# Starting credits on the handshake semaphores of the modulation, dense SwiGLU and expert loops, and a pool-issued credit for the expert output row buffer

A Trainium2 kernel in raw Bass, reviewed for correctness before it was run.

## The reference

~~~python
import jax, jax.numpy as jnp
from jax import lax
import numpy as np
D_MODEL = 1024
BATCH = 1
SEQ = 512
DEPTH = 2
D_LRU = D_MODEL // 2
D_SC = D_MODEL - D_LRU
D_MIX = D_LRU + D_SC
LRU_HEADS = 8
LRU_HEAD_DIM = D_LRU // LRU_HEADS
SC_GROUPS = 8
LRU_CONV = 4
SC_CONV = 3
LRU_C = 8.0
D_IN = 2 * D_LRU + 3 * D_SC
D_FF = 2816
N_EXPERTS = 8
TOP_K = 2
D_FF_EXPERT = 1408
N_DENSE = (DEPTH + 1) // 2
N_MOE = DEPTH // 2
EPS = 1e-6
kernel_name = "hymba_rglru_shortconv_moe_adaln"
def rms_norm(x, g):
    xf = x.astype(jnp.float32)
    y = xf * lax.rsqrt(jnp.mean(xf * xf, axis=-1, keepdims=True) + EPS)
    return (y * g.astype(jnp.float32)).astype(x.dtype)
def group_rms_norm(y, g, n_groups):
    b, s, ch = y.shape
    yf = y.astype(jnp.float32).reshape(b, s, n_groups, ch // n_groups)
    yf = yf * lax.rsqrt(jnp.mean(yf * yf, axis=-1, keepdims=True) + EPS)
    return (yf.reshape(b, s, ch) * g.astype(jnp.float32)).astype(y.dtype)
def causal_depthwise_conv(x, w):
    k, ch = w.shape
    return lax.conv_general_dilated(
        x, w[:, None, :].astype(x.dtype), window_strides=(1,), padding=[(k - 1, 0)],
        dimension_numbers=("NWC", "WIO", "NWC"), feature_group_count=ch)
def adaln(c, w_mod, b_mod):
    m = jax.nn.silu(c) @ w_mod + b_mod
    shift, scale, gate = jnp.split(m, 3, axis=-1)
    return shift[:, None, :], scale[:, None, :], gate[:, None, :]
def rg_lru(x, w_a, b_a, w_i, b_i, lam):
    b, s, _ = x.shape
    xh = x.reshape(b, s, LRU_HEADS, LRU_HEAD_DIM)
    r = jax.nn.sigmoid(jnp.einsum("bshi,hij->bshj", xh, w_a) + b_a).reshape(b, s, D_LRU)
    i = jax.nn.sigmoid(jnp.einsum("bshi,hij->bshj", xh, w_i) + b_i).reshape(b, s, D_LRU)
    log_a = -LRU_C * r.astype(jnp.float32) * jax.nn.softplus(-lam.astype(jnp.float32))
    a = jnp.exp(log_a)
    u = jnp.sqrt(-jnp.expm1(2.0 * log_a)) * (i * x).astype(jnp.float32)
    def combine(left, right):
        a1, b1 = left
        a2, b2 = right
        return a1 * a2, a2 * b1 + b2
    _, h = lax.associative_scan(combine, (a, u), axis=1)
    return h.astype(x.dtype)
def hybrid_mixer(h, w_in, lru_conv_w, lru_conv_b, lru_wa, lru_ba, lru_wi, lru_bi, lru_lambda,
                 sc_conv_w, gn_lru, gn_sc, w_out):
    u = h @ w_in
    x_lru, g_lru, b_sc, c_sc, x_sc = jnp.split(
        u, [D_LRU, 2 * D_LRU, 2 * D_LRU + D_SC, 2 * D_LRU + 2 * D_SC], axis=-1)
    xc = causal_depthwise_conv(x_lru, lru_conv_w) + lru_conv_b
    y_lru = jax.nn.gelu(g_lru) * rg_lru(xc, lru_wa, lru_ba, lru_wi, lru_bi, lru_lambda)
    y_sc = b_sc * causal_depthwise_conv(c_sc * x_sc, sc_conv_w)
    y = jnp.concatenate([group_rms_norm(y_lru, gn_lru, LRU_HEADS),
                         group_rms_norm(y_sc, gn_sc, SC_GROUPS)], axis=-1)
    return y @ w_out
def swiglu(h, w1, w3, w2):
    return (jax.nn.silu(h @ w1) * (h @ w3)) @ w2
def moe_swiglu(h, w_router, b_router, w1, w3, w2):
    b, s, d = h.shape
    t = h.reshape(b * s, d)
    logits = t.astype(jnp.float32) @ w_router.astype(jnp.float32) + b_router.astype(jnp.float32)
    vals, idx = lax.top_k(logits, TOP_K)
    wts = jax.nn.softmax(vals, axis=-1)
    combine = jnp.sum(jax.nn.one_hot(idx, N_EXPERTS, dtype=jnp.float32) * wts[..., None],
                      axis=1).astype(h.dtype)
    out = jnp.zeros_like(t)
    for e in range(N_EXPERTS):
        out = out + combine[:, e:e + 1] * swiglu(t, w1[e], w3[e], w2[e])
    return out.reshape(b, s, d)
def setup_inputs(seed: int = 0) -> dict:
    key = jax.random.key(seed)
    ks = iter(jax.random.split(key, 40))
    f32 = jnp.float32
    def nrm(shape, scale):
        return jax.random.normal(next(ks), shape, f32) * scale
    def gain(shape):
        return 1.0 + nrm(shape, 0.02)
    x = nrm((BATCH, SEQ, D_MODEL), 1.0)
    c = nrm((BATCH, D_MODEL), 1.0)
    mix_norm = gain((DEPTH, D_MODEL))
    mix_mod_w = nrm((DEPTH, D_MODEL, 3 * D_MODEL), 0.5 * D_MODEL ** -0.5)
    mix_mod_b = nrm((DEPTH, 3 * D_MODEL), 0.02)
    w_in = nrm((DEPTH, D_MODEL, D_IN), D_MODEL ** -0.5)
    lru_conv_w = nrm((DEPTH, LRU_CONV, D_LRU), LRU_CONV ** -0.5)
    lru_conv_b = nrm((DEPTH, D_LRU), 0.02)
    lru_wa = nrm((DEPTH, LRU_HEADS, LRU_HEAD_DIM, LRU_HEAD_DIM), LRU_HEAD_DIM ** -0.5)
    lru_ba = nrm((DEPTH, LRU_HEADS, LRU_HEAD_DIM), 0.02)
    lru_wi = nrm((DEPTH, LRU_HEADS, LRU_HEAD_DIM, LRU_HEAD_DIM), LRU_HEAD_DIM ** -0.5)
    lru_bi = nrm((DEPTH, LRU_HEADS, LRU_HEAD_DIM), 0.02)
    a_c = jax.random.uniform(next(ks), (DEPTH, D_LRU), f32, 0.9, 0.999)
    a_base = a_c ** (1.0 / LRU_C)
    lru_lambda = jnp.log(a_base) - jnp.log1p(-a_base)
    sc_conv_w = nrm((DEPTH, SC_CONV, D_SC), SC_CONV ** -0.5)
    gn_lru = gain((DEPTH, D_LRU))
    gn_sc = gain((DEPTH, D_SC))
    w_out = nrm((DEPTH, D_MIX, D_MODEL), D_MIX ** -0.5)
    ffn_norm = gain((DEPTH, D_MODEL))
    ffn_mod_w = nrm((DEPTH, D_MODEL, 3 * D_MODEL), 0.5 * D_MODEL ** -0.5)
    ffn_mod_b = nrm((DEPTH, 3 * D_MODEL), 0.02)
    dense_w1 = nrm((N_DENSE, D_MODEL, D_FF), D_MODEL ** -0.5)
    dense_w3 = nrm((N_DENSE, D_MODEL, D_FF), D_MODEL ** -0.5)
    dense_w2 = nrm((N_DENSE, D_FF, D_MODEL), D_FF ** -0.5)
    router_w = nrm((N_MOE, D_MODEL, N_EXPERTS), D_MODEL ** -0.5)
    router_b = nrm((N_MOE, N_EXPERTS), 0.01)
    exp_w1 = nrm((N_MOE, N_EXPERTS, D_MODEL, D_FF_EXPERT), D_MODEL ** -0.5)
    exp_w3 = nrm((N_MOE, N_EXPERTS, D_MODEL, D_FF_EXPERT), D_MODEL ** -0.5)
    exp_w2 = nrm((N_MOE, N_EXPERTS, D_FF_EXPERT, D_MODEL), D_FF_EXPERT ** -0.5)
    final_norm = gain((D_MODEL,))
    return {"x": x, "c": c, "mix_norm": mix_norm, "mix_mod_w": mix_mod_w, "mix_mod_b": mix_mod_b,
            "w_in": w_in, "lru_conv_w": lru_conv_w, "lru_conv_b": lru_conv_b,
            "lru_wa": lru_wa, "lru_ba": lru_ba, "lru_wi": lru_wi, "lru_bi": lru_bi,
            "lru_lambda": lru_lambda, "sc_conv_w": sc_conv_w, "gn_lru": gn_lru, "gn_sc": gn_sc,
            "w_out": w_out, "ffn_norm": ffn_norm, "ffn_mod_w": ffn_mod_w, "ffn_mod_b": ffn_mod_b,
            "dense_w1": dense_w1, "dense_w3": dense_w3, "dense_w2": dense_w2,
            "router_w": router_w, "router_b": router_b,
            "exp_w1": exp_w1, "exp_w3": exp_w3, "exp_w2": exp_w2, "final_norm": final_norm}
def reference(x, c, mix_norm, mix_mod_w, mix_mod_b, w_in, lru_conv_w, lru_conv_b,
              lru_wa, lru_ba, lru_wi, lru_bi, lru_lambda, sc_conv_w, gn_lru, gn_sc, w_out,
              ffn_norm, ffn_mod_w, ffn_mod_b, dense_w1, dense_w3, dense_w2,
              router_w, router_b, exp_w1, exp_w3, exp_w2, final_norm):
    for l in range(DEPTH):
        shift, scale, gate = adaln(c, mix_mod_w[l], mix_mod_b[l])
        h = rms_norm(x, mix_norm[l]) * (1.0 + scale) + shift
        y = hybrid_mixer(h, w_in[l], lru_conv_w[l], lru_conv_b[l], lru_wa[l], lru_ba[l],
                         lru_wi[l], lru_bi[l], lru_lambda[l], sc_conv_w[l], gn_lru[l], gn_sc[l],
                         w_out[l])
        x = x + gate * y
        shift, scale, gate = adaln(c, ffn_mod_w[l], ffn_mod_b[l])
        h = rms_norm(x, ffn_norm[l]) * (1.0 + scale) + shift
        j = l // 2
        if l % 2 == 0:
            f = swiglu(h, dense_w1[j], dense_w3[j], dense_w2[j])
        else:
            f = moe_swiglu(h, router_w[j], router_b[j], exp_w1[j], exp_w3[j], exp_w2[j])
        x = x + gate * f
    return rms_norm(x, final_norm)
_drawn_inputs = setup_inputs
def setup_inputs(seed=0):
    import zlib
    import numpy as np
    out = dict(_drawn_inputs(seed))
    spreads = {}
    factors = {'mix_norm': 3.703,
     'lru_ba': 8.0,
     'lru_bi': 8.0,
     'gn_lru': 6.511,
     'gn_sc': 7.955,
     'ffn_norm': 3.774,
     'router_b': 7.021,
     'final_norm': 2.754}
    for name, (base, spread) in spreads.items():
        noise = np.random.default_rng([zlib.crc32(name.encode()), seed]).standard_normal(out[name].shape)
        drawn = base * np.exp(spread * noise) if base else spread * noise
        out[name] = __import__('jax').numpy.asarray(drawn.astype(out[name].dtype))
    for name, factor in factors.items():
        out[name] = (out[name] * factor).astype(out[name].dtype)
    return out
~~~

## The kernel before

This version passed the check below.

Parts that the change does not touch are left out, as marked.

~~~python
from contextlib import ExitStack
import concourse.bass as bass
from concourse import mybir
F32 = mybir.dt.float32
F32R = mybir.dt.float32r
I32 = mybir.dt.int32
U32 = mybir.dt.uint32
ALU = mybir.AluOpType
ACT = mybir.ActivationFunctionType
AX = mybir.AxisListType
P = 128
EPS = 1e-6
LRU_C = 8.0
def trunk_kernel(nc, x, c, mix_norm, mix_mod_w, mix_mod_b, w_in, lru_conv_w, lru_conv_b, lru_wa, lru_ba,
                 lru_wi, lru_bi, lru_lambda, sc_conv_w, gn_lru, gn_sc, w_out, ffn_norm, ffn_mod_w,
                 ffn_mod_b, dense_w1, dense_w3, dense_w2, router_w, router_b, exp_w1, exp_w3, exp_w2,
                 final_norm, out):
    _, T, D = x.shape
    DEPTH = w_in.shape[0]
    K = D // P
    TT = T // P
    DL = lru_conv_w.shape[2]
    J = DL // P
    LT, ST = lru_conv_w.shape[1], sc_conv_w.shape[1]
    HD = lru_wa.shape[2]
    FF = dense_w1.shape[2]
    FB = FF // P
    assert T == 512 and K == 8 and J == 4 and HD * 2 == P and DEPTH == 2 and FB == 22
    E = router_w.shape[2]
    FE = exp_w1.shape[3]
    FEB = FE // P
    EG = 4
    EC = FE // EG
    assert E == 8 and FE % P == 0 and FE % EG == 0 and EC <= 512 and D == 1024
    MAX_TILES = 2 * T // P + E - 1
    MIN_TILES = 2 * T // P
    MAX_TRIPS = 2 * T // (2 * P) + E - 1
    TR = MAX_TRIPS + 1
    W2_CUT = [0, 3, 6, 9, FEB]
    WHOLE = [0] + [(g + 1) * EC // P for g in range(EG)]
    EU = 2 * EG + len(W2_CUT) - 1
    EUF = max(K * EC, 3 * D)
    RAWS = 4
    assert EU % RAWS == 0 and EU % 2 == 0 and max(b - a for a, b in zip(WHOLE, WHOLE[1:])) * P <= 512
    UF = 2048
    WIN_U = w_in.shape[2] // (2 * P)
    WOUT_U = D // (2 * P)
    UP_U = FB
    DOWN_U = 2 * K
    U_WIN, U_WOUT = [0, 0], [0, 0]
    U_WOUT[0] = WIN_U
    U_UP = U_WOUT[0] + WOUT_U
    U_DOWN = U_UP + UP_U
    U_WIN[1] = U_DOWN + DOWN_U
    U_WOUT[1] = U_WIN[1] + WIN_U
    U_END = U_WOUT[1] + WOUT_U
    MC = 3 * P
    MG = 3 * D // MC
    KH = K // 2
    with ExitStack() as ctx:
        def sem(name):
            return ctx.enter_context(nc.semaphore(name))
# ... lines 63 to 78 left out
        R_CW, R_CB, R_BA, R_BI, R_LAM, R_SW, R_GL, R_GS, R_C, R_FN, R_END = (
# ... lines 80 to 115 left out
        XPW = LT - 1 + T
# ... lines 117 to 124 left out
        CXW = ST - 1 + T
# ... lines 126 to 131 left out
        ZT = 2 * KH * MC // D
        ZEROS = -(-(MAX_TILES + 1) // ZT) + -(-(MAX_TILES + 1 - MIN_TILES) // ZT)
# ... lines 134 to 163 left out
        h_sorted = nc.dram_tensor("h_sorted", ((MAX_TILES + 1) * P, D), F32)
        y_sorted = nc.dram_tensor("y_sorted", ((MAX_TILES + 1) * P, D), F32)
        banks = ctx.enter_context(nc.psum_tensor("banks", [P, 8, 512], F32))
        MODS_BANK = 7
        TOK_BANKS = (1, 2, 3, 7)
# ... lines 169 to 188 left out
        mod_step = sem("mod_step")
        mod_mm = sem("mod_mm")
        mods_ready = sem("mods_ready")
        x_upd = sem("x_upd")
# ... lines 193 to 217 left out
        silu_done = sem("silu_done")
        prod_done = sem("prod_done")
        ah_done = sem("ah_done")
        al_done = sem("al_done")
        out_stored = [sem("out_stored0"), sem("out_stored1")]
        rw_loaded = sem("rw_loaded")
# ... lines 224 to 242 left out
        e_lo_done = sem("e_lo_done")
        e_used = sem("e_used")
        e_silu_done = sem("e_silu_done")
        hid_done = sem("hid_done")
        at_turned = sem("at_turned")
        at_hi_done = sem("at_hi_done")
        at_lo_done = sem("at_lo_done")
        y_read = sem("y_read")
        y_stored = sem("y_stored")
        trips_over = sem("trips_over")
        diag_ready = sem("diag_ready")
        row_done = sem("row_done")
        row_ready = sem("row_ready")
        picked_in = [sem("picked_in0"), sem("picked_in1")]
        mix_done = sem("mix_done")
        xo_ready = sem("xo_ready")
        osum_ready = sem("osum_ready")
        oroot_ready = sem("oroot_ready")
        o_ready = sem("o_ready")
# ... lines 262 to 273 left out
        FH = FB // 2
        DOWN_F = FH * P
        def k_of(t, s, n=K):
            return t[:, s, 0:n * (UF // K if n == K else P)].rearrange("p (k n) -> p k n", k=n)
        def block_of(t, n):
            return t[:, bass.ds(n, 1), :].rearrange("p a t -> p (a t)")
# ... lines 280 to 352 left out
        def _(pool):
# ... lines 354 to 375 left out
            def mod_loads(m):
# ... lines 377 to 381 left out
                if m == 0:
                    for h in range(2):
                        load(0, h, None)
                with pool.Fori(0 if m else 1, MG) as g:
                    for h in range(2):
                        load(g, h, g * 8 + (8 * MG * m + 4 * h - 4))
            def gate_loads(l):
                if l:
                    pool.wait_ge(gemm_done, 2 * U_WIN[1])
                    pool.wait_ge(hl_done, K * 3)
                else:
                    pool.wait_ge(x_upd, K)
                nc.gpsimd.memset(gate_w[:], 0.0).then_inc(gw_zero, 1)
# ... lines 395 to 413 left out
            mod_loads(3)
            pool.wait_ge(mod_step, 8 * MG * 4)
            nc.gpsimd.memset(mod_buf[:], 0.0).then_inc(zeros_ready, 1)
            pool.wait_ge(zeros_ready, 1)
# ... lines 418 to 427 left out
                for which in range(2):
                    pool.indirect_dma_start(
                        out=h_sorted.ap(), out_offset=bass.IndirectOffsetOnAxis(ap=slots_i[:, which, a:a + 1], axis=0),
                        in_=h_tok[:, a, :], in_offset=None).then_inc(sorted_stored, 16)
            pool.wait_ge(sorted_stored, 16 * 2 * TT)
            pool.wait_ge(table_ready, 1)
            def load_rows(i):
                t0 = pool.value_load(table[0:1, 1, bass.ds(i, 1)], min_val=0, max_val=MAX_TILES - 1)
                pool.dma_start(h_rows[:], hs_v[:, bass.ds(t0, 2), :]).then_inc(rows_in, 16)
            load_rows(0)
            trips = pool.value_load(table[0:1, 3, 0:1], min_val=1, max_val=MAX_TRIPS)
            with pool.Fori(0, trips) as i:
                pool.wait_ge(ht_turned, i * 4 + 4)
                load_rows(i + 1)
                pool.wait_ge(y_read, i + 2)
                t0 = pool.value_load(table[0:1, 1, bass.ds(i, 1)], min_val=0, max_val=MAX_TILES - 1)
                two = pool.value_load(table[0:1, 2, bass.ds(i, 1)], min_val=0, max_val=1)
                with pool.If(two > 0):
                    pool.dma_start(ys_v[:, bass.ds(t0, 2), :], y_rows[:]).then_inc(y_stored, 16)
                with pool.Else():
                    pool.dma_start(ys_v[:, bass.ds(t0, 1), :], y_rows[:, 0:1]).then_inc(y_stored, 16)
                pool.nop()
            pool.wait_ge(rows_in, trips * 16 + 16)
            pool.wait_ge(y_stored, trips * 16)
            pool.sem_inc(trips_over, 1)
            pool.wait_ge(trips_over, 1)
            for a in range(TT):
                if a >= 2:
                    pool.wait_ge(xo_ready, a - 1)
                for which in range(2):
                    pool.indirect_dma_start(
                        out=picked[:, a % 2, which, :], out_offset=None, in_=y_sorted.ap(),
                        in_offset=bass.IndirectOffsetOnAxis(ap=slots_i[:, which, a:a + 1], axis=0)
# ... lines 461 to 463 left out
        BASE = {}
# ... lines 465 to 470 left out
        PHASES = [("win0", U_WIN[0], WIN_U), ("wout0", U_WOUT[0], WOUT_U), ("up", U_UP, UP_U),
                  ("down", U_DOWN, DOWN_U), ("win1", U_WIN[1], WIN_U), ("wout1", U_WOUT[1], WOUT_U)]
        def unit_info(u):
            for name, first, n in PHASES:
                if first <= u < first + n:
                    per = 32 if name == "up" else 16
                    return BASE[name] + per * ((u - first) // 2 + 1), DOWN_F if name == "down" else UF
            return None
        @block.scalar
        def _(act):
# ... lines 481 to 485 left out
            def split(u, s, loaded=None, n=None):
                if loaded is None:
                    if u >= U_END:
                        return
                    loaded, n = unit_info(u)
                act.wait_ge(raw_loaded[s], loaded)
                if not isinstance(u, int) or u >= 2:
                    act.wait_ge(gemm_done, (u - 1) * 2)
                nc.scalar.activation(w_hi[:, s, 0:n], raw[:, s, 0:n], ACT.Copy).then_inc(hi_done, 1)
            act.sem_inc(proj_read, 4)
            act.wait_ge(par_ready, 2)
            nc.scalar.activation(silu_c[:], par2[:, R_C:R_C + K], ACT.Silu).then_inc(silu_ready, 1)
            link(nc.scalar.activation(small[:, 0], par2[:, R_LAM:R_LAM + 2 * J], ACT.Abs))
            nc.scalar.activation(small[:, 1], small[:, 0], ACT.Exp, scale=-1.0).then_inc(decay_step, 1)
            def square(n):
                act.wait_ge(x_upd, n + 1)
                if n >= 1:
                    act.wait_ge(ssq_acc, n)
                nc.scalar.activation(tmp_b[:], xT[:, n % K], ACT.Square).then_inc(sq_done, 1)
            for k in range(K):
# ... lines 506 to 524 left out
            def mixer(l):
                u0 = U_WIN[l]
                def evacuate(u, i):
# ... lines 528 to 530 left out
                    if q == 0:
                        nc.scalar.activation(xpad[:, j, LT - 1:LT - 1 + T], ps, ACT.Copy).then_inc(xpad_ready, 1)
                        act.wait_ge(xpad_ready, J * l + j + 1)
                        act.sem_inc(proj_read, 1)
                    elif q == 1:
                        nc.scalar.activation(gel[:, j], ps, ACT.Gelu_apprx_tanh).then_inc(proj_read, 1)
# ... lines 537 to 564 left out
                def group_squares(y, half, j):
                    n = 8 * l + 4 * half + j
                    act.wait_ge(y_ready, n + 1 if half else 8 * l + J)
                    if j >= 2:
                        act.wait_ge(stat_done, stat_of(l, 1 + 4 * half + j - 2) + 1)
# ... lines 570 to 607 left out
                    group_hi(bsc, 1, j)
                n0 = 8 + 16 * l
                for u in range(WOUT_U):
                    for i in range(2):
                        square(n0 + 2 * u + i)
                    split(U_WOUT[l] + u + 2, u % 2)
            def hidden(g, s, ahead):
                n = g * 2 + s
                act.wait_ge(gemm_done, (n + U_UP) * 2 + 1)
                act.wait_ge(prod_done, n)
                nc.scalar.activation(tmp_a[:], banks[:, 2 * s], ACT.Silu).then_inc(silu_done, 1)
                act.wait_ge(prod_done, n + 1)
                nc.scalar.activation(block_of(act_hi, n), tmp_b[:],
                                     ACT.Copy).then_inc(ah_done, 1)
                if ahead is None:
                    split(n + (U_UP + 2), s, BASE["up"] + 32 * (g + 2), UF)
                else:
                    split(ahead, s)
            norm(0, 0)
            mixer(0)
            norm(1, stat_of(0, 9))
# ... lines 629 to 633 left out
            def down(m, bank, last):
                for s in range(2):
                    if last:
                        split(U_WIN[1] + s, s)
                    else:
                        split(m * 2 + (U_DOWN + 2 + s), s, m * 16 + (BASE["down"] + 32), DOWN_F)
                act.wait_ge(x_upd, m + (16 + 1))
# ... lines 641 to 675 left out
            def e_split(i, j):
                n = K * EC if j < 2 * EG else (W2_CUT[j - 2 * EG + 1] - W2_CUT[j - 2 * EG]) * D
                act.wait_ge(e_loaded[j % RAWS], i * (16 * EU // RAWS) + 16 * (j // RAWS + 1))
                act.wait_ge(e_used, i * EU + (j + 1))
                nc.scalar.activation(e_hi[:, j % 2, 0:n], e_raw[:, j % RAWS, 0:n], ACT.Copy).then_inc(e_hi_done, 1)
            def trip(i, tiles):
                def at_split(g):
                    f0, f1 = WHOLE[g], WHOLE[g + 1]
                    act.wait_ge(at_turned, i * EG + (g + 1))
                    for a in range(tiles):
                        ins = nc.scalar.activation(at_hi[:, f0:f1, P * a:P * a + P],
                                                   banks[:, 4 + a, 0:P * (f1 - f0)].rearrange("p (f n) -> p f n", n=P),
                                                   ACT.Copy)
                    ins.then_inc(at_hi_done, 1)
                e_split(i, 0)
                e_split(i, 1)
                act.wait_ge(e_used, i * EU + 2)
                y_copy(i)
                for j in range(EU - 2):
                    g = j // 2
                    if j < 2 * EG and j % 2 == 0:
                        act.wait_ge(e_used, i * EU + (j + 3))
                        act.wait_ge(hid_done, i * EG + g)
                        nc.scalar.activation(e_silu[:, 0:tiles], banks[:, 0:tiles, 0:EC], ACT.Silu).then_inc(e_silu_done, 1)
                    e_split(i, j + 2)
                    if j in (3, 5, 7):
                        at_split((j - 3) // 2)
                    if j == 8:
                        at_split(3)
                act.wait_ge(y_stored, i * 16)
                ht_split(i + 1)
            ht_split(0)
            trips = act.value_load(table[0:1, 3, 0:1], min_val=1, max_val=MAX_TRIPS)
            with act.Fori(0, trips) as i:
                two = act.value_load(table[0:1, 2, bass.ds(i, 1)], min_val=0, max_val=1)
                with act.If(two > 0):
                    trip(i, 2)
                with act.Else():
                    trip(i, 1)
                act.nop()
            act.wait_ge(e_used, trips * EU + 2)
            y_copy(trips)
            for which, t in enumerate((gate_row, gain_row)):
                for b in range(2):
# ... lines 720 to 728 left out
        def _(dve):
# ... lines 730 to 734 left out
            def split(u, s, n=None):
                if n is None:
                    if u >= U_END:
                        return
                    n = unit_info(u)[1]
                dve.wait_ge(hi_done, u + 1)
                nc.vector.tensor_tensor(w_lo[:, s, 0:n], raw[:, s, 0:n], w_hi[:, s, 0:n].bitcast(F32),
                                        ALU.subtract).then_inc(lo_done, 1)
            def mod_group(n):
                dve.wait_ge(mod_mm, n)
                for h in range(2):
                    dve.wait_ge(mod_loaded[h], n * 16 + 16)
                    for k in range(KH):
                        i = KH * h + k
                        scalar = silu_c[:, i:i + 1]
                        if i == 0:
                            ins = nc.vector.tensor_scalar(mod_acc[:], mod_buf[:, h, k], scalar, None, ALU.mult)
                        else:
                            dve.wait_ge(mod_step, n * 8 + i)
                            ins = nc.vector.scalar_tensor_tensor(out=mod_acc[:], in0=mod_buf[:, h, k], scalar=scalar,
                                                                 in1=mod_acc[:], op0=ALU.mult, op1=ALU.add)
                        ins.then_inc(mod_step, 1)
            def mod_finish(m):
                dve.wait_ge(mod_mm, MG * (m + 1))
                link(nc.vector.tensor_tensor(mods[:, m], banks[:, MODS_BANK, 24 * m:24 * m + 24],
                                             par1[:, 24 * m:24 * m + 24], ALU.add))
                gain = 96 + (2 * K if m % 2 else 0) + K * (m // 2)
                nc.vector.scalar_tensor_tensor(out=mod_gain[:, m], in0=mods[:, m, K:2 * K], scalar=1.0,
                                               in1=par1[:, gain:gain + K], op0=ALU.add,
                                               op1=ALU.mult).then_inc(mods_ready, 1)
            def add_square(n):
                dve.wait_ge(sq_done, n + 1)
                if n % K == 0:
                    nc.vector.tensor_copy(tmp_a[:], tmp_b[:]).then_inc(ssq_acc, 1)
                else:
                    dve.wait_ge(ssq_acc, n)
                    nc.vector.tensor_tensor(tmp_a[:], tmp_a[:], tmp_b[:], ALU.add).then_inc(ssq_acc, 1)
# ... lines 772 to 782 left out
            def residual(n, m, bank, nth, count):
                dve.wait_ge(gemm_done, count)
                xm = block_of(xT, m)
                gate = mods[:, nth, bass.ds(m + 2 * K, 1)]
                nc.vector.scalar_tensor_tensor(out=xm, in0=banks[:, bank], scalar=gate, in1=xm,
                                               op0=ALU.mult, op1=ALU.add).then_inc(x_upd, 1)
                dve.wait_ge(x_upd, n + 1)
                dve.sem_inc(res_read, 1)
            dve.sem_inc(res_read, 4)
            dve.sem_inc(pair_read, 2)
            dve.wait_ge(rows_turned, 1)
            nc.vector.tensor_copy(par1[:], banks[:, 4, 0:PT1R]).then_inc(par_ready, 1)
            dve.wait_ge(rows_turned, 2)
            nc.vector.tensor_copy(par2[:], banks[:, 5, 0:R_END]).then_inc(par_ready, 1)
            for k in range(K):
                add_square(k)
            dve.wait_ge(silu_ready, 1)
            split(0, 0)
            split(1, 1)
            with dve.Fori(0, MG) as g:
                mod_group(g)
            dve.wait_ge(decay_step, 1)
# ... lines 805 to 818 left out
            def mixer(l):
# ... lines 820 to 849 left out
                def gated_conv(j):
                    dve.wait_ge(gemm_done, 2 * (u0 + 8 + j // 2) + 1 + j % 2)
                    link(nc.vector.tensor_tensor(cxpad[:, j % 2, ST - 1:CXW], banks[:, j], csc[:, j], ALU.mult))
                    dve.sem_inc(proj_read, 1)
                    w = [par2[:, R_SW + ST * J * l + J * t + j:R_SW + ST * J * l + J * t + j + 1] for t in range(ST)]
                    link(nc.vector.tensor_scalar(ti[:, j % 2], cxpad[:, j % 2, ST - 1:CXW], w[ST - 1], None, ALU.mult))
# ... lines 856 to 859 left out
                def group_norm(y, half, j):
                    st = stat_of(l, 1 + 4 * half + j)
                    gain = par2[:, (R_GS if half else R_GL) + J * l + j:(R_GS if half else R_GL) + J * l + j + 1]
                    dve.wait_ge(stat_read, st + 1)
                    link(nc.vector.reciprocal(ta[:, j % 2], ta[:, j % 2]))
# ... lines 865 to 867 left out
                def group_lo(y, half, j):
                    dve.wait_ge(yh_done, 8 * l + 4 * half + j + 1)
                    nc.vector.tensor_tensor(y_lo[:, 4 * half + j], y[:, j], y_hi[:, 4 * half + j].bitcast(F32),
                                            ALU.subtract).then_inc(yl_done, 1)
                mod_group(MG * m_next)
                for u in range(WIN_U):
                    if u == 9:
# ... lines 875 to 897 left out
                    if u % 2 == 0:
                        mod_group(MG * m_next + 1 + u // 2)
                gated_conv(2)
                gated_conv(3)
# ... lines 902 to 906 left out
                for u in range(WOUT_U):
# ... lines 908 to 911 left out
                            split(U_WOUT[l] + u + 2, u % 2)
                        add_square(n)
                    if u % 2 == 0:
                        mod_group(MG * m_next + 6 + u // 2)
                mod_finish(m_next)
            def hidden(g, s, ahead):
                n = g * 2 + s
                dve.wait_ge(gemm_done, (n + U_UP) * 2 + 2)
                dve.wait_ge(silu_done, n + 1)
                dve.wait_ge(ah_done, n)
                dve.wait_ge(al_done, n)
                nc.vector.tensor_tensor(tmp_b[:], banks[:, 2 * s + 1], tmp_a[:], ALU.mult).then_inc(prod_done, 1)
                dve.wait_ge(prod_done, n + 1)
                dve.sem_inc(pair_read, 1)
                dve.wait_ge(ah_done, n + 1)
                nc.vector.tensor_tensor(block_of(act_lo, n), tmp_b[:],
                                        block_of(act_hi, n).bitcast(F32),
                                        ALU.subtract).then_inc(al_done, 1)
                if ahead is None:
                    split(n + (U_UP + 2), s, UF)
                else:
                    split(ahead, s)
            mod_finish(0)
            norm(0, 0)
            mixer(0)
            norm(1, stat_of(0, 9))
            with dve.Fori(0, MG) as g:
                hidden(g, 0, None)
                mod_group(g + 2 * MG)
                hidden(g, 1, None)
            with dve.Fori(MG, UP_U // 2 - 1) as g:
                hidden(g, 0, None)
                hidden(g, 1, None)
# ... lines 945 to 948 left out
            def down(m, bank, last):
                for s in range(2):
                    if last:
                        split(U_WIN[1] + s, s)
                    else:
                        split(m * 2 + (U_DOWN + 2 + s), s, DOWN_F)
                residual(m + 16, m, bank, 1, m * 4 + (2 * U_DOWN + 4))
# ... lines 956 to 1019 left out
            ins.then_inc(slots_ready, 1)
            expert, first, after, one, ge0, ge1 = (tb[:, n] for n in range(6))
            number = iota_f[:, 0:TR]
            link(nc.vector.memset(tb[:, 0:3], 0.0))
            link(nc.vector.scalar_tensor_tensor(out=run, in0=trip0, scalar=-2.0, in1=tile0, op0=ALU.mult, op1=ALU.add))
            for e in range(E):
# ... lines 1026 to 1028 left out
                link(nc.vector.tensor_tensor(one, ge0, ge1, ALU.subtract))
                link(nc.vector.scalar_tensor_tensor(out=first, in0=one, scalar=run[:, e:e + 1], in1=first,
                                                    op0=ALU.mult, op1=ALU.add))
                link(nc.vector.scalar_tensor_tensor(out=after, in0=one, scalar=tile_c[:, e:e + 1], in1=after,
                                                    op0=ALU.mult, op1=ALU.add))
            link(nc.vector.scalar_tensor_tensor(out=first, in0=number, scalar=2.0, in1=first, op0=ALU.mult, op1=ALU.add))
            link(nc.vector.tensor_tensor(one, after, first, ALU.subtract))
            link(nc.vector.tensor_scalar(one, one, 2.0, None, ALU.is_ge))
            link(nc.vector.tensor_scalar(expert, expert, float(E - 1), None, ALU.min))
            link(nc.vector.tensor_scalar(first, first, float(MAX_TILES - 1), None, ALU.min))
            link(nc.vector.tensor_copy(table[:, 0], expert))
            link(nc.vector.tensor_copy(table[:, 1], first))
            link(nc.vector.tensor_copy(table[:, 2], one))
            nc.vector.tensor_copy(table[:, 3, 0:1], trip_c[:, E - 1:E]).then_inc(table_ready, 1)
# ... lines 1043 to 1053 left out
            def e_split(i, j):
                n = K * EC if j < 2 * EG else (W2_CUT[j - 2 * EG + 1] - W2_CUT[j - 2 * EG]) * D
                dve.wait_ge(e_hi_done, i * EU + (j + 1))
                nc.vector.tensor_tensor(e_lo[:, j % 2, 0:n], e_raw[:, j % RAWS, 0:n], e_hi[:, j % 2, 0:n].bitcast(F32),
                                        ALU.subtract).then_inc(e_lo_done, 1)
            def trip(i, tiles):
                def at_split(g):
                    f0, f1 = WHOLE[g], WHOLE[g + 1]
                    dve.wait_ge(at_hi_done, i * EG + (g + 1))
                    for a in range(tiles):
                        part = (slice(None), slice(f0, f1), slice(P * a, P * a + P))
                        ins = nc.vector.tensor_tensor(at_lo[part],
                                                      banks[:, 4 + a, 0:P * (f1 - f0)].rearrange("p (f n) -> p f n", n=P),
                                                      at_hi[part].bitcast(F32), ALU.subtract)
                    ins.then_inc(at_lo_done, 1)
                e_split(i, 0)
                e_split(i, 1)
                for j in range(EU - 2):
                    g = j // 2
                    e_split(i, j + 2)
                    if j < 2 * EG and j % 2 == 1:
                        dve.wait_ge(e_used, i * EU + (j + 3))
                        dve.wait_ge(e_silu_done, i * EG + (g + 1))
                        nc.vector.tensor_tensor(hid[:, 0:tiles, EC * g:EC * g + EC], banks[:, 2:2 + tiles, 0:EC],
                                                e_silu[:, 0:tiles], ALU.mult).then_inc(hid_done, 1)
                    if j in (3, 5, 7):
                        at_split((j - 3) // 2)
                    if j == 8:
                        at_split(3)
                ht_split(i + 1)
            dve.sem_inc(e_lo_done, RAWS)
            ht_split(0)
            trips = dve.value_load(table[0:1, 3, 0:1], min_val=1, max_val=MAX_TRIPS)
            with dve.Fori(0, trips) as i:
                two = dve.value_load(table[0:1, 2, bass.ds(i, 1)], min_val=0, max_val=1)
                with dve.If(two > 0):
# ... lines 1090 to 1092 left out
                dve.nop()
            dve.wait_ge(e_lo_done, trips * EU + RAWS)
            for k in range(K):
                nc.vector.tensor_scalar(diag[:, 0, k], ident[:], mods[:, 3, 2 * K + k:2 * K + k + 1], None,
# ... lines 1097 to 1122 left out
        def _(pe):
# ... lines 1124 to 1127 left out
            def mod_sum(n):
                pe.wait_ge(mod_step, n * 8 + 8)
                for b in range(MC // P):
                    last = nc.tensor.matmul(banks[:, MODS_BANK, bass.ds(n * 3 + b, 1)], mod_acc[:, b * P:(b + 1) * P],
                                            ones[:], start=True, stop=True)
                last.then_inc(mod_mm, 1)
            def stat(st, matrix, values):
                if st >= 2:
                    pe.wait_ge(stat_read, st - 1)
                nc.tensor.matmul(banks[:, 6 - st % 2], matrix, values, start=True, stop=True).then_inc(stat_done, 1)
            def unit_of_two(u, s, x_hi, x_lo, bank, credit):
                pe.wait_ge(lo_done, u + 1)
                for i in range(2):
                    pe.wait_ge(*credit(i))
                    for k in range(K):
                        cols = slice(2 * P * k + P * i, 2 * P * k + P * i + P)
                        last = product(banks[:, bank + i], w_hi[:, s, cols], w_lo[:, s, cols], x_hi[:, k], x_lo[:, k],
                                       k == 0, k == K - 1)
                    last.then_inc(gemm_done, 1)
            pe.wait_ge(const_ready, 11)
            pe.wait_ge(rows_loaded, 16 * 16)
            nc.tensor.transpose(banks[:, 4, 0:PT1R], rows[0:PT1R, 0, :], ident[0:PT1R, 0:PT1R]).then_inc(rows_turned, 1)
            nc.tensor.transpose(banks[:, 5, 0:R_END], rows[0:R_END, 1, :], ident[0:R_END, 0:R_END]).then_inc(rows_turned, 1)
            pe.wait_ge(x_loaded, 16)
            for k in range(K):
                if k >= 4:
                    pe.wait_ge(x_upd, k - 3)
                for a in range(TT):
                    last = nc.tensor.transpose(banks[:, k % 4, a * P:(a + 1) * P], xrow[:, a, k * P:(k + 1) * P], ident[:])
# ... lines 1157 to 1160 left out
            def mixer(l):
                u0, m_next = U_WIN[l], 2 * l + 1
                norm(2 * l, stat_of(l, 0))
                if l == 0:
                    with pe.Fori(0, MG) as g:
                        mod_sum(g)
                mod_sum(MG * m_next)
                pe.wait_ge(hl_done, K * (2 * l + 1))
                def trip(q):
                    for s in range(2):
                        unit_of_two(q * 2 + (u0 + s), s, h_hi, h_lo, 2 * s,
                                    lambda i: (proj_read, q * 4 + (20 * l + 2 * s + i + 1)))
                    mod_sum(q + (MG * m_next + 1))
                def gates(pair):
                    pe.wait_ge(gw_loaded, 64 * (l + 1))
# ... lines 1176 to 1200 left out
                with pe.Fori(0, WOUT_U // 2) as q:
                    for s in range(2):
                        unit_of_two(q * 2 + (U_WOUT[l] + s), s, y_hi, y_lo, 2 * s,
                                    lambda i: (res_read, q * 4 + (16 * l + 2 * s + i + 1)))
                    mod_sum(q + (MG * m_next + 6))
            def up(n, s):
                pe.wait_ge(lo_done, n + (U_UP + 1))
# ... lines 1208 to 1215 left out
            norm(1, stat_of(0, 9))
            pe.wait_ge(hl_done, K * 2)
            with pe.Fori(0, MG) as g:
                for s in range(2):
                    up(g * 2 + s, s)
                mod_sum(g + 2 * MG)
            with pe.Fori(MG, UP_U // 2) as g:
                for s in range(2):
                    up(g * 2 + s, s)
            pe.wait_ge(al_done, FB)
            with pe.Fori(0, K // 2) as mm:
                for i in range(2):
                    pe.wait_ge(res_read, mm * 2 + (8 + i + 3))
                    for h in range(2):
                        pe.wait_ge(lo_done, mm * 4 + (U_DOWN + 2 * i + h + 1))
                        for f in range(FH):
                            cols = slice(P * f, P * f + P)
                            last = product(banks[:, i], w_hi[:, h, cols], w_lo[:, h, cols], act_hi[:, h * FH + f],
                                           act_lo[:, h * FH + f], h == 0 and f == 0, h == 1 and f == FH - 1)
# ... lines 1235 to 1243 left out
            last.then_inc(logits_done, 1)
            def token_major(src, first, n):
                m = first + n
                if m >= 4:
                    pe.wait_ge(tok_read, m - 3)
# ... lines 1249 to 1263 left out
                pe.wait_ge(rows_in, i * 16 + 16)
                for n in range(4):
                    for q in range(4):
                        k = 4 * (n % 2) + q
                        last = nc.tensor.transpose(banks[:, (4, 5, 0, 1)[n], P * q:P * q + P],
                                                   h_rows[:, n // 2, P * k:P * k + P], ident[:])
                    last.then_inc(ht_turned, 1)
            def trip(i, tiles):
                def turn_hidden(g):
                    pe.wait_ge(hid_done, i * EG + (g + 1))
                    pe.wait_ge(at_lo_done, i * EG + g)
                    for a in range(tiles):
                        for q, f in enumerate(range(WHOLE[g], WHOLE[g + 1])):
                            last = nc.tensor.transpose(banks[:, 4 + a, P * q:P * q + P], hid[:, a, P * f:P * f + P], ident[:])
                    last.then_inc(at_turned, 1)
                pe.wait_ge(ht_lo_done, i * 4 + 4)
                for j in range(EU):
                    s = j % 2
                    pe.wait_ge(e_lo_done, i * EU + (j + 1 + RAWS))
                    if j < 2 * EG:
                        g, w = j // 2, j % 2
                        if w == 0:
                            pe.wait_ge(e_silu_done, i * EG + g)
                        else:
                            pe.wait_ge(hid_done, i * EG + g)
                            if g == 0:
                                pe.wait_ge(y_read, i + 1)
                        for a in range(tiles):
                            for k in range(K):
                                cols = slice(EC * k, EC * k + EC)
                                part = (slice(None), k, slice(P * a, P * a + P))
                                last = product(banks[:, 2 * w + a, 0:EC], ht_hi[part], ht_lo[part], e_hi[:, s, cols],
                                               e_lo[:, s, cols], k == 0, k == K - 1)
                    else:
                        if j == 2 * EG:
                            pe.wait_ge(y_read, i + 1)
                        f0, f1 = W2_CUT[j - 2 * EG], W2_CUT[j - 2 * EG + 1]
                        pe.wait_ge(at_lo_done, i * EG + (3 if j < 10 else 4))
                        for a in range(tiles):
                            for half in range(2):
                                for f in range(f0, f1):
                                    cols = slice(D * (f - f0) + 512 * half, D * (f - f0) + 512 * half + 512)
                                    part = (slice(None), f, slice(P * a, P * a + P))
                                    last = product(banks[:, (6, 2)[a] + half], at_hi[part], at_lo[part], e_hi[:, s, cols],
                                                   e_lo[:, s, cols], f == 0, f == FEB - 1)
                    last.then_inc(e_used, 1)
                    if j in (3, 5, 7):
                        turn_hidden((j - 3) // 2)
                    if j == 8:
                        turn_hidden(3)
                    if j == 9:
                        pe.wait_ge(at_lo_done, i * EG + EG)
                        turn_rows(i + 1)
            pe.sem_inc(e_used, 2)
            pe.wait_ge(sorted_stored, 16 * 2 * TT)
            pe.wait_ge(tok_read, 4 * TT)
            pe.wait_ge(table_ready, 1)
            turn_rows(0)
            trips = pe.value_load(table[0:1, 3, 0:1], min_val=1, max_val=MAX_TRIPS)
            with pe.Fori(0, trips) as i:
                two = pe.value_load(table[0:1, 2, bass.ds(i, 1)], min_val=0, max_val=1)
                with pe.If(two > 0):
# ... lines 1326 to 1328 left out
                pe.nop()
            pe.wait_ge(y_read, trips + 1)
            for which in range(2):
                for k in range(K):
# ... lines 1333 to 1338 left out
INPUTS = ["x", "c", "mix_norm", "mix_mod_w", "mix_mod_b", "w_in", "lru_conv_w", "lru_conv_b", "lru_wa", "lru_ba",
# ... lines 1340 to 1342 left out
def kernel(**inputs):
# ... lines 1344 to 1348 left out
    args = {n: nc.dram_tensor(f"in_{n}", arrays[f"in_{n}"].shape, F32, kind="ExternalInput").ap() for n in INPUTS}
    out = nc.dram_tensor("out", arrays["in_x"].shape, F32, kind="ExternalOutput")
# ... lines 1351 to 1354 left out
~~~

## The change

The change gives seven handshake semaphores (`mod_mm`, `ah_done`, `prod_done`, `al_done`, `e_silu_done`, `hid_done`, `at_lo_done`) one initial credit from their producing engine and raises every wait on them by one. First-pass waits then ask for a real increment instead of zero. For the expert output rows, pool now waits for each store to land inside its own loop and passes a compute-style credit, `y_free`, to the scalar engine. The scalar engine no longer waits directly on the DMA semaphore `y_stored`, and pool's wait after the loop becomes redundant and is removed.

~~~diff
--- before.py
+++ after.py
@@ -248,8 +248,9 @@
         at_hi_done = sem("at_hi_done")
         at_lo_done = sem("at_lo_done")
         y_read = sem("y_read")
         y_stored = sem("y_stored")
+        y_free = sem("y_free")
         trips_over = sem("trips_over")
         diag_ready = sem("diag_ready")
         row_done = sem("row_done")
         row_ready = sem("row_ready")
@@ -433,8 +434,9 @@
             pool.wait_ge(table_ready, 1)
             def load_rows(i):
                 t0 = pool.value_load(table[0:1, 1, bass.ds(i, 1)], min_val=0, max_val=MAX_TILES - 1)
                 pool.dma_start(h_rows[:], hs_v[:, bass.ds(t0, 2), :]).then_inc(rows_in, 16)
+            pool.sem_inc(y_free, 1)
             load_rows(0)
             trips = pool.value_load(table[0:1, 3, 0:1], min_val=1, max_val=MAX_TRIPS)
             with pool.Fori(0, trips) as i:
                 pool.wait_ge(ht_turned, i * 4 + 4)
@@ -446,10 +448,11 @@
                     pool.dma_start(ys_v[:, bass.ds(t0, 2), :], y_rows[:]).then_inc(y_stored, 16)
                 with pool.Else():
                     pool.dma_start(ys_v[:, bass.ds(t0, 1), :], y_rows[:, 0:1]).then_inc(y_stored, 16)
                 pool.nop()
+                pool.wait_ge(y_stored, i * 16 + 16)
+                pool.sem_inc(y_free, 1)
             pool.wait_ge(rows_in, trips * 16 + 16)
-            pool.wait_ge(y_stored, trips * 16)
             pool.sem_inc(trips_over, 1)
             pool.wait_ge(trips_over, 1)
             for a in range(TT):
                 if a >= 2:
@@ -492,8 +495,10 @@
                 if not isinstance(u, int) or u >= 2:
                     act.wait_ge(gemm_done, (u - 1) * 2)
                 nc.scalar.activation(w_hi[:, s, 0:n], raw[:, s, 0:n], ACT.Copy).then_inc(hi_done, 1)
             act.sem_inc(proj_read, 4)
+            act.sem_inc(ah_done, 1)
+            act.sem_inc(e_silu_done, 1)
             act.wait_ge(par_ready, 2)
             nc.scalar.activation(silu_c[:], par2[:, R_C:R_C + K], ACT.Silu).then_inc(silu_ready, 1)
             link(nc.scalar.activation(small[:, 0], par2[:, R_LAM:R_LAM + 2 * J], ACT.Abs))
             nc.scalar.activation(small[:, 1], small[:, 0], ACT.Exp, scale=-1.0).then_inc(decay_step, 1)
@@ -613,11 +618,11 @@
                     split(U_WOUT[l] + u + 2, u % 2)
             def hidden(g, s, ahead):
                 n = g * 2 + s
                 act.wait_ge(gemm_done, (n + U_UP) * 2 + 1)
-                act.wait_ge(prod_done, n)
+                act.wait_ge(prod_done, n + 1)
                 nc.scalar.activation(tmp_a[:], banks[:, 2 * s], ACT.Silu).then_inc(silu_done, 1)
-                act.wait_ge(prod_done, n + 1)
+                act.wait_ge(prod_done, n + 2)
                 nc.scalar.activation(block_of(act_hi, n), tmp_b[:],
                                      ACT.Copy).then_inc(ah_done, 1)
                 if ahead is None:
                     split(n + (U_UP + 2), s, BASE["up"] + 32 * (g + 2), UF)
@@ -694,16 +699,16 @@
                 for j in range(EU - 2):
                     g = j // 2
                     if j < 2 * EG and j % 2 == 0:
                         act.wait_ge(e_used, i * EU + (j + 3))
-                        act.wait_ge(hid_done, i * EG + g)
+                        act.wait_ge(hid_done, i * EG + (g + 1))
                         nc.scalar.activation(e_silu[:, 0:tiles], banks[:, 0:tiles, 0:EC], ACT.Silu).then_inc(e_silu_done, 1)
                     e_split(i, j + 2)
                     if j in (3, 5, 7):
                         at_split((j - 3) // 2)
                     if j == 8:
                         at_split(3)
-                act.wait_ge(y_stored, i * 16)
+                act.wait_ge(y_free, i + 1)
                 ht_split(i + 1)
             ht_split(0)
             trips = act.value_load(table[0:1, 3, 0:1], min_val=1, max_val=MAX_TRIPS)
             with act.Fori(0, trips) as i:
@@ -740,9 +745,9 @@
                 dve.wait_ge(hi_done, u + 1)
                 nc.vector.tensor_tensor(w_lo[:, s, 0:n], raw[:, s, 0:n], w_hi[:, s, 0:n].bitcast(F32),
                                         ALU.subtract).then_inc(lo_done, 1)
             def mod_group(n):
-                dve.wait_ge(mod_mm, n)
+                dve.wait_ge(mod_mm, n + 1)
                 for h in range(2):
                     dve.wait_ge(mod_loaded[h], n * 16 + 16)
                     for k in range(KH):
                         i = KH * h + k
@@ -754,9 +759,9 @@
                             ins = nc.vector.scalar_tensor_tensor(out=mod_acc[:], in0=mod_buf[:, h, k], scalar=scalar,
                                                                  in1=mod_acc[:], op0=ALU.mult, op1=ALU.add)
                         ins.then_inc(mod_step, 1)
             def mod_finish(m):
-                dve.wait_ge(mod_mm, MG * (m + 1))
+                dve.wait_ge(mod_mm, MG * (m + 1) + 1)
                 link(nc.vector.tensor_tensor(mods[:, m], banks[:, MODS_BANK, 24 * m:24 * m + 24],
                                              par1[:, 24 * m:24 * m + 24], ALU.add))
                 gain = 96 + (2 * K if m % 2 else 0) + K * (m // 2)
                 nc.vector.scalar_tensor_tensor(out=mod_gain[:, m], in0=mods[:, m, K:2 * K], scalar=1.0,
@@ -789,8 +794,10 @@
                 dve.wait_ge(x_upd, n + 1)
                 dve.sem_inc(res_read, 1)
             dve.sem_inc(res_read, 4)
             dve.sem_inc(pair_read, 2)
+            for first in (prod_done, al_done, hid_done, at_lo_done):
+                dve.sem_inc(first, 1)
             dve.wait_ge(rows_turned, 1)
             nc.vector.tensor_copy(par1[:], banks[:, 4, 0:PT1R]).then_inc(par_ready, 1)
             dve.wait_ge(rows_turned, 2)
             nc.vector.tensor_copy(par2[:], banks[:, 5, 0:R_END]).then_inc(par_ready, 1)
@@ -917,14 +924,14 @@
             def hidden(g, s, ahead):
                 n = g * 2 + s
                 dve.wait_ge(gemm_done, (n + U_UP) * 2 + 2)
                 dve.wait_ge(silu_done, n + 1)
-                dve.wait_ge(ah_done, n)
-                dve.wait_ge(al_done, n)
+                dve.wait_ge(ah_done, n + 1)
+                dve.wait_ge(al_done, n + 1)
                 nc.vector.tensor_tensor(tmp_b[:], banks[:, 2 * s + 1], tmp_a[:], ALU.mult).then_inc(prod_done, 1)
-                dve.wait_ge(prod_done, n + 1)
+                dve.wait_ge(prod_done, n + 2)
                 dve.sem_inc(pair_read, 1)
-                dve.wait_ge(ah_done, n + 1)
+                dve.wait_ge(ah_done, n + 2)
                 nc.vector.tensor_tensor(block_of(act_lo, n), tmp_b[:],
                                         block_of(act_hi, n).bitcast(F32),
                                         ALU.subtract).then_inc(al_done, 1)
                 if ahead is None:
@@ -1072,9 +1079,9 @@
                     g = j // 2
                     e_split(i, j + 2)
                     if j < 2 * EG and j % 2 == 1:
                         dve.wait_ge(e_used, i * EU + (j + 3))
-                        dve.wait_ge(e_silu_done, i * EG + (g + 1))
+                        dve.wait_ge(e_silu_done, i * EG + (g + 2))
                         nc.vector.tensor_tensor(hid[:, 0:tiles, EC * g:EC * g + EC], banks[:, 2:2 + tiles, 0:EC],
                                                 e_silu[:, 0:tiles], ALU.mult).then_inc(hid_done, 1)
                     if j in (3, 5, 7):
                         at_split((j - 3) // 2)
@@ -1143,8 +1150,9 @@
                         cols = slice(2 * P * k + P * i, 2 * P * k + P * i + P)
                         last = product(banks[:, bank + i], w_hi[:, s, cols], w_lo[:, s, cols], x_hi[:, k], x_lo[:, k],
                                        k == 0, k == K - 1)
                     last.then_inc(gemm_done, 1)
+            pe.sem_inc(mod_mm, 1)
             pe.wait_ge(const_ready, 11)
             pe.wait_ge(rows_loaded, 16 * 16)
             nc.tensor.transpose(banks[:, 4, 0:PT1R], rows[0:PT1R, 0, :], ident[0:PT1R, 0:PT1R]).then_inc(rows_turned, 1)
             nc.tensor.transpose(banks[:, 5, 0:R_END], rows[0:R_END, 1, :], ident[0:R_END, 0:R_END]).then_inc(rows_turned, 1)
@@ -1221,9 +1229,9 @@
                 mod_sum(g + 2 * MG)
             with pe.Fori(MG, UP_U // 2) as g:
                 for s in range(2):
                     up(g * 2 + s, s)
-            pe.wait_ge(al_done, FB)
+            pe.wait_ge(al_done, FB + 1)
             with pe.Fori(0, K // 2) as mm:
                 for i in range(2):
                     pe.wait_ge(res_read, mm * 2 + (8 + i + 3))
                     for h in range(2):
@@ -1269,10 +1277,10 @@
                                                    h_rows[:, n // 2, P * k:P * k + P], ident[:])
                     last.then_inc(ht_turned, 1)
             def trip(i, tiles):
                 def turn_hidden(g):
-                    pe.wait_ge(hid_done, i * EG + (g + 1))
-                    pe.wait_ge(at_lo_done, i * EG + g)
+                    pe.wait_ge(hid_done, i * EG + (g + 2))
+                    pe.wait_ge(at_lo_done, i * EG + (g + 1))
                     for a in range(tiles):
                         for q, f in enumerate(range(WHOLE[g], WHOLE[g + 1])):
                             last = nc.tensor.transpose(banks[:, 4 + a, P * q:P * q + P], hid[:, a, P * f:P * f + P], ident[:])
                     last.then_inc(at_turned, 1)
@@ -1282,11 +1290,11 @@
                     pe.wait_ge(e_lo_done, i * EU + (j + 1 + RAWS))
                     if j < 2 * EG:
                         g, w = j // 2, j % 2
                         if w == 0:
-                            pe.wait_ge(e_silu_done, i * EG + g)
+                            pe.wait_ge(e_silu_done, i * EG + (g + 1))
                         else:
-                            pe.wait_ge(hid_done, i * EG + g)
+                            pe.wait_ge(hid_done, i * EG + (g + 1))
                             if g == 0:
                                 pe.wait_ge(y_read, i + 1)
                         for a in range(tiles):
                             for k in range(K):
@@ -1297,9 +1305,9 @@
                     else:
                         if j == 2 * EG:
                             pe.wait_ge(y_read, i + 1)
                         f0, f1 = W2_CUT[j - 2 * EG], W2_CUT[j - 2 * EG + 1]
-                        pe.wait_ge(at_lo_done, i * EG + (3 if j < 10 else 4))
+                        pe.wait_ge(at_lo_done, i * EG + (4 if j < 10 else 5))
                         for a in range(tiles):
                             for half in range(2):
                                 for f in range(f0, f1):
                                     cols = slice(D * (f - f0) + 512 * half, D * (f - f0) + 512 * half + 512)
@@ -1311,9 +1319,9 @@
                         turn_hidden((j - 3) // 2)
                     if j == 8:
                         turn_hidden(3)
                     if j == 9:
-                        pe.wait_ge(at_lo_done, i * EG + EG)
+                        pe.wait_ge(at_lo_done, i * EG + (EG + 1))
                         turn_rows(i + 1)
             pe.sem_inc(e_used, 2)
             pe.wait_ge(sorted_stored, 16 * 2 * TT)
             pe.wait_ge(tok_read, 4 * TT)
~~~

## The check

The check is the build for the chip, then a run in the instruction-level simulator with its race detector on. The run must end, and the outputs must be finite and agree with the reference within bounds. The ways it can end:

A. it passes
B. a data race: two accesses to the same memory (SBUF, PSUM or DRAM) that nothing orders, a PSUM bank conflict among them
C. a semaphore race: a wait that different increments can meet, or an increment or clear that is not ordered with a wait and can change what the wait sees
D. deadlock or hang: instructions wait on each other for ever, whether the build finds the cycle, the simulator stops, or the run times out
E. NaN or inf turns up in an output or on the way
F. wrong values: finite, but they differ from the reference by more than the check allows
G. a read of memory that was never written or still holds another tile's data, or an access out of bounds
H. the build refuses the kernel: no space, an operand or instruction that the hardware rules do not allow, or a check of the builder such as low-precision accumulation
I. the chip stops the program with an error

## The review, before the run

The main risk is an off-by-one: where nothing else orders the pair or supplies the count, a wait left at its old value is one increment too weak and opens a race, and a wait raised without its credit hangs. Each semaphore is counted below.

**Dense SwiGLU, n = 0..21.**
- `prod_done` starts at 1 from the DVE loop `for first in (...)`. Before silu n, ACT waits for n+1, which is the credit plus products 0..n-1, so `tmp_a` is free. ACT and DVE then both wait for n+2, which is product n.
- `ah_done` starts at 1 from ACT. DVE waits for n+1 before overwriting `tmp_b`, and for n+2 before subtracting `act_hi`. ACT cannot post copy n before product n, so n+1 cannot be met early.
- `al_done` starts at 1. DVE waits for n+1. PE's `al_done, FB + 1` is 23, against 1 + 22 increments.
- `silu_done` has no credit and its wait stays at n+1, which is consistent.

**Modulation.** `pe.sem_inc(mod_mm, 1)` stands before PE's first wait. `mod_group(n)` waits for n+1, so sums 0..n-1 have finished reading `mod_acc`. `mod_finish(m)` waits for MG*(m+1)+1. With MG = 8 and m = 0 that is 9, against 1 + 8.

**Expert trips, EG = 4.**
- `e_silu_done`: DVE needs g+2 to read `e_silu`. PE needs g+1 before overwriting banks 0 and 1. Both are the old values plus one.
- `hid_done`: ACT waits for i*EG+g+1 before rewriting `e_silu`. PE waits for the same count before overwriting banks 2 and 3, and for g+2 in `turn_hidden(g)`.
- `at_lo_done`: `turn_hidden(g)` waits for g+1 before reusing banks 4 and 5. The down matmuls wait for 4 or 5, previously 3 or 4. The wait before `turn_rows(i + 1)` is EG+1. Through `at_turned`, that also implies the last hid and silu, so banks 0 and 1 are free.

Bank ownership in PSUM is therefore unchanged. PE writes and ACT/DVE reads of one bank remain separated by the same events.

**y_rows.** `y_copy(i+1)` must not overwrite `y_rows` until store i-1 has landed; that store carries the data of `y_copy(i)`. Near the end of trip i, ACT waits for `y_free` ≥ i+1, which is the initial credit plus pool trips 0..i-1. Each pool credit follows `pool.wait_ge(y_stored, i * 16 + 16)`. Trip 0 needs 1, which is given before `load_rows(0)`. The final `y_copy(trips)` is covered by the last trip's wait for `trips`. Pool cannot post credit i+2 before `y_copy(i+1)`, so the wait cannot be met early.

**Gather from y_sorted.** The removed wait for `trips * 16` is implied by the last iteration's wait on the same engine. At least one trip runs (`min_val=1`). The indirect reads stay ordered after every store.

**Deadlock.** The new blocking wait in pool depends only on a DMA already issued. Pool trip i already blocked on `y_read` ≥ i+2. `load_rows(i + 1)` is still issued before that wait, so PE's `turn_rows(i + 1)` gets its rows as before. ACT trip i needs pool trip i-1, which needs `y_copy(i)` at the head of ACT trip i. There is no cycle.

**Semaphore races.** Each credited semaphore is incremented by one engine only, with the credit first in its program. The previous version passed with the same pattern in `dve.sem_inc(e_lo_done, RAWS)` and `pe.sem_inc(e_used, 2)`. Wait-then-`sem_inc` relaying was also in use, through `pair_read` and `res_read`. `y_stored` now has only one store in flight at a time, which suits the DMA page of the Trainium skill: only the full increment of 16 means the data has landed.

**Build.** One more semaphore is added, with 256 per core in the skill overview. The loop variable `first` in DVE is reassigned by the later tuple before its use there. `pool.nop()` still follows the If/Else. No shape, dtype or arithmetic changes, so numerics and initialisation are as before.

The place that deserves least trust is the omitted code, where an unshifted wait on a credited semaphore could hide. Every wait on these seven semaphores that is shown has been shifted, and the producers' roles leave no obvious need for another.

Chances: A 92%, B 3%, C 2%, D 1.5%, E 0.2%, F 0.5%, G 0.2%, H 0.5%, I 0.1%.

Forecast: A

## The result

The version passed the check.

## Which parts matter

Each of these was run through the same check:

- the change without its part at lines 496 to 698 (from `act.wait_ge(par_ready, 2)`) of the kernel before: failed with a data race ("RaceCondition: Single-core race (core 0) / WRITE(tmp_a_70) without proper synchronization with prior op READ(tmp_a_70) which is DVE instruction #323, but this WRITE is only synchronized with DVE instructions through #322. / Prior Instruction I-2529 : DVE TensorTensor wait:S[al_done]>=R[DVE_tmp_2524] out=[dt.float32@tmp_b_71_set:[[512, 128], [1, 512]]] in=[dt.float32@banks_set+512:[[4096, 128], [1, 512]], dt.float32@tmp_a_70_set:[[512, 128], [1, 512]]] op=AluOpType.mult  update:S[prod_done]++1")
- the change without its part at lines 793 to 1076 (from `dve.wait_ge(rows_turned, 1)`) of the kernel before: deadlocked ("DeadlockException: Deadlock detected! / simulate(): machine quiescent with 6 timeline(s) still parked — deadlock: /   core 0 I-1120: parked on SemWait { wait: SyncWait { sync_type: semaphore, id: 152, ant_name: Some("prod_done"), wait_mode: sem_ge_reg, wait_value: None, wait_reg: Some("Activation_tmp_1117") }, receive_overhead_ns: 8 }")
- the change without its part at lines 1286 to 1315 (from `pe.wait_ge(e_silu_done, i * EG + g)`) of the kernel before: failed with a data race ("PsumBankConflict: PSUM bank conflict (core 0): PE WRITE(banks) and the earlier DVE READ(banks) both use PSUM bank 2, partitions 0-31, and nothing orders them: the earlier instruction is DVE instruction #820 and engine PE is only synchronized with DVE instructions through #819. Two engines may not access one 2048-byte PSUM bank within the same 32-partition quadrant at the same time, reads included and whether or not their bytes overlap (here partitions 0-127 on DVE and 0-127 on PE): the bank is one single-ported RAM per partition and the hardware does not")

## Why

Each of the seven credited semaphores is given one credit by its own producer, and every printed wait on it is raised by one. Each wait therefore still names the same real event as before. Three runs with a part left out show what happens when that pairing is broken.

**ACT's part, lines 496 to 698.** This part holds `act.sem_inc(ah_done, 1)`, `act.sem_inc(e_silu_done, 1)` and ACT's shifted waits on `prod_done` and `hid_done`. Without it, DVE still gives `prod_done` its credit, while ACT waits with the old counts.
- For block n+1 the old wait before the silu asks for n+1. The credit plus products 0..n-1 already meet that.
- ACT may then overwrite `tmp_a` while product n still reads it. The run reported this race: a WRITE of `tmp_a_70` ordered only through DVE #322, against the TensorTensor read at #323.
- In the full change the wait is `act.wait_ge(prod_done, n + 1)` for block n, which is the credit plus n products.

**DVE's part, lines 793 to 1076.** This part holds the credits `for first in (prod_done, al_done, hid_done, at_lo_done):` and DVE's shifted waits in `hidden` and in the expert `trip`; its `mod_mm` waits lie outside it. Without it, nothing has raised `prod_done` when ACT reaches its first block.
- In ACT's code order, `act.wait_ge(prod_done, n + 1)` stands before the silu that raises `silu_done`.
- In DVE's code order, `dve.wait_ge(silu_done, n + 1)` stands before the product that raises `prod_done`.
- For n = 0 ACT waits for a first increment that only DVE's product can give, and DVE waits for ACT's silu. The run deadlocked with an instruction parked on `prod_done`. With the credit, count 1 is there from the start.

**PE's part, lines 1286 to 1315.** This part holds the shifted waits before the expert up matmuls, before the down matmuls and before `turn_rows(i + 1)`. Without it, for w = 1 the old wait `hid_done >= i * EG + g` is one product short.
- At j = 2g+1 with g ≥ 1, PE also waits on `e_lo_done` for weight piece 2g+1. Its count j+1+RAWS is the four credits plus j+1 splits.
- In DVE's loop that split is `e_split(i, j + 2)` at DVE's own j = 2g-1. The next DVE compute instruction, after two waits, is the product that reads banks 2 and 3 for group g-1.
- PE is thus ordered up to the split and not up to the product. The reported pair fits: DVE #820 reads bank 2, and PE is synchronized only through #819.
- In the full change `pe.wait_ge(hid_done, i * EG + (g + 1))` covers that product.

**Output rows.** Near the end of trip i, ACT waits for `y_free` ≥ i+1, which is the credit plus pool trips 0..i-1. Each pool credit follows `pool.wait_ge(y_stored, i * 16 + 16)`, so those stores have landed. The dropped wait after the loop is implied by the last trip, since `min_val=1` gives at least one. Dropping pool's wait inside the loop would let the credit run ahead of the store (not run).

**Modulation.** `pe.sem_inc(mod_mm, 1)` pairs with waits for `n + 1` and `MG * (m + 1) + 1`. Left at `n`, DVE could overwrite `mod_acc` while PE still reads it (not run).

**Not settled.** The three runs remove whole parts, so they do not isolate each line. The waits in `turn_hidden`, `al_done, FB + 1`, `mod_mm` and `y_free` rest on counting and on the full version's pass. Nor do the runs show that the version before needed the credits: it passed without them.

## On a chip

The pass covers the number of expert trips that the tested inputs gave; the code reads that number from `table` at run time, and other counts rest on the counting above. The Trainium skill's page "PSUM — Partial Sum Buffer" says that sequencer-only instructions, semaphore operations among them, can run before earlier engine work has completed. The new `y_free` credit is safe from that because pool waits on the store's own completion count first; no chip run is shown.

## The review in hindsight

The forecast was right. The deciding step was counting each semaphore as credit plus real increments, after stating that, where nothing else orders the pair or supplies the count, a wait left at its old value "is one increment too weak and opens a race, and a wait raised without its credit hangs". The part-out runs gave both outcomes: races on `tmp_a` and on PSUM bank 2, and a deadlock on `prod_done`.

One remark overstates a gain: "`y_stored` now has only one store in flight at a time". By the review's own accounting, pool's store i carries the data of `y_copy(i+1)`. In the old code that copy already followed `act.wait_ge(y_stored, i * 16)`, which means stores 0..i-1 had landed. One store at a time was therefore already the case; the forecast does not depend on it.

## What to carry to other kernels

When a semaphore gains a starting credit, list every wait on it on every engine and check that each one moves by the same amount. A wait left behind can be met one event early, and races unless something else orders the pair; a wait moved without the credit can deadlock on its first pass. For a weak wait, look for what else orders the pair: here, with PE's part left out, PE was ordered up to the instruction just before the one that mattered, through another semaphore. When a credit relays a DMA's completion, check that the relaying engine first waits for the full count.
